# A change to a kernel

A Trainium2 kernel in raw Bass. Each change is traced through the code before it is run; then its result is given, and at the end why.

## The inputs

From the reference program:

~~~python
D_MODEL = 1024
BATCH = 1
SEQ = 256
DEPTH = 2
HEAD_DIM = 64
MOBA_HEADS = 8
MOBA_BLOCK = 256
MOBA_TOPK = 3
MOBA_Q_CHUNK = 32
SSM_D_INNER = D_MODEL
SSM_HEADDIM = 64
SSM_HEADS = SSM_D_INNER // SSM_HEADDIM
SSM_GROUPS = 4
SSM_STATE = 128
SSM_CONV = 4
SSM_CHUNK = 128
DT_MIN = 0.001
DT_MAX = 0.1
A_INIT_MAX = 16.0
DIL_HEADS = D_MODEL // HEAD_DIM
DIL_BRANCHES = ((128, 1), (512, 4), (2048, 16))
DIL_BLOCK = 128
REL_BUCKETS = 32
REL_MAX_DIST = 2048
REL_HEADS = max(MOBA_HEADS, DIL_HEADS)
FFN_DENSE = 2816
N_EXPERTS = 8
MOE_TOPK = 2
FFN_EXPERT = 3584
DEEPNORM_ALPHA = (2.0 * DEPTH) ** 0.25
DEEPNORM_BETA = (8.0 * DEPTH) ** -0.25
LN_EPS = 1e-5
RMS_EPS = 1e-5
N_EVEN = (DEPTH + 1) // 2
N_ODD = DEPTH // 2
MOBA_W = MOBA_HEADS * HEAD_DIM
SSM_BC = SSM_GROUPS * SSM_STATE
SSM_XBC = SSM_D_INNER + 2 * SSM_BC
EVEN_SPLITS = (MOBA_W, 2 * MOBA_W, 3 * MOBA_W, 3 * MOBA_W + SSM_D_INNER, 3 * MOBA_W + SSM_D_INNER + SSM_XBC)
EVEN_MIX = MOBA_W + SSM_D_INNER
~~~

The reference program's inputs, by name, type and shape:

~~~text
x: float32 [1, 256, 1024]
rel_bias: float32 [32, 16]
ln_mix_g: float32 [2, 1024]
ln_mix_b: float32 [2, 1024]
ln_ffn_g: float32 [2, 1024]
ln_ffn_b: float32 [2, 1024]
even_w_in: float32 [1, 1024, 4624]
even_conv_w: float32 [1, 4, 2048]
even_conv_b: float32 [1, 2048]
even_dt_bias: float32 [1, 16]
even_A_log: float32 [1, 16]
even_D: float32 [1, 16]
even_norm_g: float32 [1, 1024]
even_w_out: float32 [1, 1536, 1024]
ffn_w_in: float32 [1, 1024, 5632]
ffn_w_down: float32 [1, 2816, 1024]
odd_w_qkv: float32 [1, 1024, 3072]
odd_w_out: float32 [1, 1024, 1024]
moe_router: float32 [1, 1024, 8]
moe_w_in: float32 [1, 8, 1024, 7168]
moe_w_down: float32 [1, 8, 3584, 1024]
~~~

## The kernel

This version passes the check below. Parts that the changes do not touch are left out, as marked.

~~~python
import math
from contextlib import ExitStack, contextmanager
import numpy as np
import concourse.bass as bass
from concourse import mybir
F32 = mybir.dt.float32
F32R = mybir.dt.float32r
BF16 = mybir.dt.bfloat16
ALU = mybir.AluOpType
ACT = mybir.ActivationFunctionType
AX_X = mybir.AxisListType.X
P = 128
# ... lines 13 to 17 left out
EH = 8
OH = 16
# ... lines 20 to 37 left out
C_ID, C_UP, C_ONE, C_SU, C_JROW, C_REV, C_IDX, C_IDX8 = 0, 128, 256, 384, 512, 640, 768, 776
C_W = 784
def shape_constants():
# ... lines 41 to 44 left out
    c[:, C_ONE:C_ONE + P] = 1.0
# ... lines 46 to 91 left out
def trunk(nc, x, rel_bias, ln_mix_g, ln_mix_b, ln_ffn_g, ln_ffn_b, even_w_in, even_conv_w,
          even_conv_b, even_dt_bias, even_A_log, even_D, even_norm_g, even_w_out,
          ffn_w_in, ffn_w_down, odd_w_qkv, odd_w_out, moe_router, moe_w_in, moe_w_down,
          const_in, hot_in, out):
    with ExitStack() as ctx:
        def sb(name, shape, dt=F32):
            return ctx.enter_context(nc.sbuf_tensor(name, shape, dt))
        def sem(name):
            return ctx.enter_context(nc.semaphore(name))
        raw = sb("raw", [P, RAW, UNIT])
        w_hi = sb("w_hi", [P, CUT, UNIT], F32R)
        w_lo = sb("w_lo", [P, CUT, UNIT], F32R)
        t_hi = sb("t_hi", [P, 12 * SEQ], F32R)
        t_lo = sb("t_lo", [P, 12 * SEQ], F32R)
        aT_hi = sb("aT_hi", [P, 512], F32R)
        aT_lo = sb("aT_lo", [P, 512], F32R)
        xn = sb("xn", [P, TT, D])
        con = sb("con", [P, C_W])
        zt = sb("zt", [P, 512], BF16)
        arena = sb("arena", [P, 17200])
        rel33 = sb("rel33", [BUCKETS + 1, OH])
        pcol = sb("pcol", [P, 80])
        w_dt = sb("w_dt", [P, KC, SH])
        hpar = sb("hpar", [P, 3, SH])
        dts = sb("dts", [P, 8, TT * SH])
        heads_first = dts[:, :, :].rearrange("p a b -> p (a b)")
        acs = sb("acs", [P, TT, SH])
        rmx = sb("rmx", [P, 2, 4])
        rneg = sb("rneg", [P, 2, 4])
        rsum = sb("rsum", [P, TT, OH])
        rinv = sb("rinv", [P, TT, OH])
        stat = sb("stat", [P, TT, 2, 6])
        mv = sb("mv", [P, TT, 2])
        rstd = sb("rstd", [P, TT, 3])
        gss = sb("gss", [P, 3, TT * SG])
        rout = sb("rout", [P, KC, NE])
        lg = sb("lg", [P, 10, TT * NE])
        l1 = sb("l1", [P, 8, TT])
# ... lines 130 to 135 stand in the diff
        ident = con[:, C_ID:C_ID + P]
        upper = con[:, C_UP:C_UP + P]
        upper_ones = con[:, C_UP:C_UP + 2 * P]
        ones = con[:, C_ONE:C_ONE + P]
        strict = con[:, C_SU:C_SU + P]
        jrow = con[:, C_JROW:C_JROW + P]
        rev = con[:, C_REV:C_REV + P]
        PADW = SEQ + CONV - 1
        xp = area(0, XBC_T * PADW).rearrange("p (c s) -> p c s", c=XBC_T)
        cv = area(4144, XBC_T * SEQ).rearrange("p (c s) -> p c s", c=XBC_T)
        zs = area(8240, TT * D).rearrange("p (t c) -> p t c", t=TT)
        v_e = area(10288, TT * 512).rearrange("p (t c) -> p t c", t=TT)
        kT_e = area(11312, 4 * SEQ).rearrange("p (c s) -> p c s", c=4)
        F_e = area(12336, EH * SEQ).rearrange("p (h s) -> p h s", h=EH)
        mix_e = area(12336, TT * 1536).rearrange("p (t c) -> p t c", t=TT)
        hot = arena[0:BUCKETS + 1, 12336:12336 + 1024].rearrange("p (l s) -> p l s", l=2)
        crow = arena[0:80, 16432:16560]
        tbs = arena[0:OH, 13360:14384].rearrange("p (l s) -> p l s", l=2)
        qz_e = area(14384, EH * SEQ).rearrange("p (h s) -> p h s", h=EH)
        normg = area(15408, D)
        work_e = area(8240, 2048)
        XP_HALF = 4 * PADW
        xs = [area(XP_HALF * h, TT * 512).rearrange("p (t c) -> p t c", t=TT) for h in range(2)]
        xdt = area(2 * XP_HALF, TT * D).rearrange("p (t c) -> p t c", t=TT)
        decay = area(10288, 4 * 384).rearrange("p (b h s) -> p b h s", b=2, h=2)
        cbm = area(16432, 768).rearrange("p (b s) -> p b s", b=2)
        gb = area(12288, 2 * D).rearrange("p (g c) -> p g c", g=2)
        F_o = area(0, OH * SEQ).rearrange("p (h s) -> p h s", h=OH)
        qz_o = area(4096, OH * SEQ).rearrange("p (h s) -> p h s", h=OH)
        kT_o = area(8192, 8 * SEQ).rearrange("p (c s) -> p c s", c=8)
        v_o = area(10240, TT * D).rearrange("p (t c) -> p t c", t=TT)
        work_o = area(14336, 2048)
        mix_o = area(4096, TT * D).rearrange("p (t c) -> p t c", t=TT)
        a_sb = area(14336, 512)
        s_sb = area(14848, 512)
        acc = area(0, TT * D).rearrange("p (t c) -> p t c", t=TT)
        Pm = area(2048, TT * P).rearrange("p (t j) -> p t j", t=TT)
        y_hi = t_hi[:, 1024:2048]
# ... lines 174 to 183 left out
        ps = ctx.enter_context(nc.psum_tensor("ps", [P, 8, 512], F32))
# ... lines 185 to 200 left out
        tr_ps = sem("tr_ps")
        tr_hi = sem("tr_hi")
        tr_lo = sem("tr_lo")
        proj_ps = sem("proj_ps")
        proj_sb = sem("proj_sb")
# ... lines 206 to 234 left out
        mix_sb = sem("mix_sb")
        wout_ps = sem("wout_ps")
        ln_var = sem("ln_var")
        ln_sd = sem("ln_sd")
        x_new = sem("x_new")
        dve_seq = sem("dve_seq")
        ln_seq = sem("ln_seq")
        h_ps = sem("h_ps")
        s_act = sem("s_act")
        a_dve = sem("a_dve")
        aT_ps = sem("aT_ps")
        aT_h = sem("aT_h")
        aT_l = sem("aT_l")
        rt_ps = sem("rt_ps")
        rt_dve = sem("rt_dve")
        rt_act = sem("rt_act")
        pm_sb = sem("pm_sb")
        ga_ps = sem("ga_ps")
        xg_h = sem("xg_h")
        xg_l = sem("xg_l")
        pmT_ps = sem("pmT_ps")
        pmT_sb = sem("pmT_sb")
        down_ps = sem("down_ps")
        yh = sem("yh")
        yl = sem("yl")
        sc_ps = sem("sc_ps")
        sc_add = sem("sc_add")
        zeroed = sem("zeroed")
        done = sem("done")
        G8 = 6
        EVEN = [("k", 512), ("q", 0), ("v", 1024), ("x", 3584), ("x", 4096),
                ("x", 2560), ("x", 3072), ("z", 1536), ("z", 2048)]
        CONV_BLOCKS = [2, 3, 0, 1]
        ODD = [("k", 1024), ("q", 0), ("v", 2048), ("k", 1536), ("q", 512), ("v", 2560)]
        PIECES = {"v": 2, "z": 2, "k": 2, "q": 4, "x": 2}
        pieces = [PIECES[k] for k, _ in EVEN + ODD]
        pieces_by = [sum(pieces[:n + 1]) for n in range(len(pieces))]
        TRANSPOSED = "kqx"
        def groups(heads):
# ... lines 274 to 286 stand in the diff
        def bank_of(n):
            return 2 if n in (len(EVEN) - 2, len(EVEN) - 1) else 2 * (n % 2)
        block = ctx.enter_context(nc.Block())
        @block.sync
        def _(sp):
            unit = Tally()
            def load(src, chunks):
                slot = unit.n % RAW
                if unit.started(RAW - 1) and (unit.loops or unit.n >= RAW):
                    sp.wait_ge(lo_done, unit.at(RAW - 1))
                dst = raw[:, slot, :].rearrange("p (k n) -> p k n", k=chunks)
                sp.dma_start(dst, src).then_inc(raw_in[slot], 16)
                unit.up()
            sp.dma_start(con[:, :], const_in[:, :]).then_inc(x_in[0], 16)
            for t in range(TT):
                sp.dma_start(xn[:, t, :], x[0, t * P:t * P + P, :]).then_inc(x_in[t], 16)
            w_in = even_w_in[0].rearrange("(k p) n -> p k n", p=P)
            c0 = EVEN[0][1]
            for part, done_in in enumerate((first_in, raw_in[0])):
                sp.dma_start(raw[:, 0, 1024 * part:1024 * part + 1024].rearrange("p (k n) -> p k n", k=2),
                             w_in[:, 2 * part:2 * part + 2, c0:c0 + 512]).then_inc(done_in, 16)
            unit.up()
            for n, (_, c0) in enumerate(EVEN):
                for half in range(0 if n else 1, 2):
                    load(w_in[:, 4 * half:4 * half + 4, c0:c0 + 512], 4)
            w_o = even_w_out[0].rearrange("(k p) n -> p k n", p=P)
            for u in range(6):
                load(w_o[:, 2 * u:2 * u + 2, :], 2)
            f_in = ffn_w_in[0].rearrange("(k p) n -> p k n", p=P)
            f_dn = ffn_w_down[0].rearrange("(k p) n -> p k n", p=P)
            def ffn_in(c):
                load(f_in[:, :, bass.ds(c, 256)], KC)
                load(f_in[:, :, bass.ds(c + FFN, 256)], KC)
            ffn_in(0)
            with rounds(sp, (FFN_STEPS - 1) // 2, {unit: 6}) as i:
                for j in range(2):
                    ffn_in(i * 512 + (j + 1) * 256)
                    load(f_dn[:, bass.ds(i * 4 + j * 2, 2), :], 2)
            load(f_dn[:, 2 * (FFN_STEPS - 1):2 * FFN_STEPS, :], 2)
            w_qkv = odd_w_qkv[0].rearrange("(k p) n -> p k n", p=P)
            for _, c0 in ODD:
# ... lines 328 to 360 left out
        def _(pool):
# ... lines 362 to 384 left out
            pool.wait_ge(tr_hi, TR_BEFORE[3])
# ... lines 386 to 393 left out
        def _(act):
            unit = Tally()
            def hi():
                n = unit.n
                turn = 16 * (n // RAW + 1)
                for i, k in unit.loops:
                    turn = i * (16 * k // RAW) + turn
                act.wait_ge(raw_in[n % RAW], turn)
                if unit.loops or n >= CUT:
                    act.wait_ge(w_used, unit.at(CUT - 1))
                act.activation(w_hi[:, n % CUT, :], raw[:, n % RAW, :], ACT.Copy).then_inc(hi_done, 1)
                unit.up()
            def transposed_hi(n):
                for j, b in enumerate(TR_BANKS[n]):
                    c = TR_CHUNK[n] + 2 * j
                    act.wait_ge(tr_ps, TR_BEFORE[n] + j + 1)
                    act.activation(mT_hi[:, c:c + 2, :].rearrange("p c s -> p (c s)"), ps[:, b, :], ACT.Copy).then_inc(tr_hi, 1)
            def project_evac(n):
                kind, c0 = (EVEN + ODD)[n]
                even = n < len(EVEN)
                act.wait_ge(proj_ps, n + 1)
                for b in range(2):
                    src = ps[:, bank_of(n) + b, :]
                    if kind == "z":
                        act.activation(zs[:, b, c0 - 1536:c0 - 1024], src, ACT.Silu).then_inc(proj_sb, 1)
                    elif kind == "v":
                        at = c0 - (1024 if even else 2048)
                        act.activation((v_e if even else v_o)[:, b, at:at + 512], src, ACT.Copy).then_inc(proj_sb, 1)
                    elif kind == "k":
                        at = (c0 - (512 if even else 1024)) // P + 2 * b
                        act.activation((kT_e if even else kT_o)[:, at:at + 2, :], src.rearrange("p (c s) -> p c s", c=2), ACT.Copy).then_inc(proj_sb, 1)
                    elif kind == "x":
                        at = (c0 - 2560) // P + 2 * b
                        act.activation(xp[:, at:at + 2, CONV - 1:], src.rearrange("p (c s) -> p c s", c=2), ACT.Copy).then_inc(proj_sb, 1)
                    else:
                        if b == 0:
                            act.wait_ge(set_up, 4 if even else 5)
                        h0 = 2 * (c0 // P + 2 * b)
                        q = qz_e if even else qz_o
                        for s in range(2):
                            rows = slice(HD * s, HD * s + HD)
                            act.activation(q[rows, h0 + s:h0 + s + 3:2, :], src[rows, :].rearrange("p (c s) -> p c s", c=2), ACT.Copy).then_inc(proj_sb, 1)
            def silu_conv(i):
                c = 4 * CONV_BLOCKS[i // 2] + 2 * (i % 2)
                act.wait_ge(conv_raw, i + 1)
                act.activation(cv[:, c:c + 2, :], cv[:, c:c + 2, :], ACT.Silu).then_inc(conv_act, 1)
            def attention(heads, work, first, s_banks, t_banks):
                pT = work[:, 1024:2048].rearrange("p (b s) -> p b s", b=2)
                p = work[:, 0:1024].rearrange("p (b s) -> p b s", b=2)
                gs = groups(heads)
                def exps(g):
                    t, hs = gs[g]
                    act.wait_ge(neg_max, first + g + 1)
                    if g >= 2:
                        act.wait_ge(pT_ps, first + g - 1)
                    w = 512 // len(hs)
                    for m, h in enumerate(hs):
                        act.activation(p[:, g % 2, m * w:(m + 1) * w], ps[:, s_banks[g % len(s_banks)], m * w:(m + 1) * w], ACT.Exp,
                                       bias=rneg[:, g % 2, m:m + 1], scale=QSCALE,
                                       accum_out=rsum[:, t, h:h + 1]).then_inc(p_sb, 1)
                def turned(g):
                    act.wait_ge(pT_ps, first + g + 1)
                    if g >= 2:
# ... lines 457 to 462 stand in the diff
            def decays(q):
                act.wait_ge(seg_sb, q + 1)
                act.activation(decay[:, q % 2, :, :], decay[:, q % 2, :, :], ACT.Exp).then_inc(dec_sb, 1)
            transposed_hi(0)
            act.wait_ge(first_in, 16)
            act.activation(w_hi[:, 0, 0:1024], raw[:, 0, 0:1024], ACT.Copy).then_inc(first_hi, 1)
            act.wait_ge(raw_in[0], 16)
            act.activation(w_hi[:, 0, 1024:2048], raw[:, 0, 1024:2048], ACT.Copy).then_inc(hi_done, 1)
            unit.up()
            hi()
            exps, turned = attention(EH, work_e, 0, [4], [5])
            for u in range(UNITS_EVEN + 1):
                if u == 16:
                    project_evac(7)
                hi()
                if u % 2 == 0 and 2 <= u and u != 16:
                    if u == 8:
                        act.wait_ge(set_up, 4)
                    project_evac(u // 2 - 1)
                if u == 5:
                    act.wait_ge(dt_dve, 1)
                    act.activation(dts[:, 2, :], dts[:, 1, :], ACT.Exp).then_inc(dt_act, 1)
                    act.activation(hpar[:, 1, :], hpar[:, 1, :], ACT.Exp).then_inc(dt_act, 1)
                if 1 <= u - ATT_FROM <= len(groups(EH)):
                    turned(u - ATT_FROM - 1)
                if 0 <= u - ATT_FROM < len(groups(EH)):
                    exps(u - ATT_FROM)
                if u == 6:
                    act.wait_ge(dt_dve, 2)
                    act.activation(dts[:, 4, :], dts[:, 3, :], ACT.Ln).then_inc(dt_act, 1)
                if u == SSD_FROM:
                    transposed_hi(1)
                if 9 <= u < 15:
# ... lines 496 to 504 stand in the diff
                    act.wait_ge(gate_sb, 2 * half + t + 1)
                    for g in range(2 * half, 2 * half + 2):
                        if n_sq:
                            act.wait_ge(sq_act, n_sq)
                        act.activation(cv[:, 0, :], mix_e[:, t, 512 + 256 * g:768 + 256 * g], ACT.Square,
                                       accum_out=gss[:, 2, SG * t + g:SG * t + g + 1]).then_inc(sq_act, 1)
                        n_sq += 1
            act.wait_ge(dt_dve, 5)
            act.activation(gss[:, 1, :], gss[:, 0, :], ACT.Sqrt).then_inc(dt_act, 1)
            transposed_hi(2)
            for _ in range(3):
                hi()
            norm_root(0, 0)
            hi()
            hi()
            norm_root(0, 1)
            transposed_hi(3)
            h_c, a_c, t_c = Tally(), Tally(), Tally()
            def ffn_silu():
                act.wait_ge(h_ps, h_c.up())
                if a_c.started():
                    act.wait_ge(a_dve, a_c.at())
                a_c.up()
                act.activation(s_sb, ps[:, 4, :], ACT.Silu).then_inc(s_act, 1)
            def ffn_hi(first=False):
                act.wait_ge(a_dve, a_c.at())
                if not first:
                    act.wait_ge(w_used, unit.at(1))
                act.activation(aT_hi[:, :], a_sb, ACT.Copy).then_inc(aT_h, 1)
            def act_turned():
                act.wait_ge(aT_ps, t_c.up())
                act.activation(aT_hi[:, :], ps[:, 2, :], ACT.Copy).then_inc(aT_h, 1)
            hi()
            ffn_silu()
            ffn_hi(first=True)
            with rounds(act, (FFN_STEPS - 1) // 2, {unit: 6, h_c: 2, a_c: 2}):
                for _ in range(2):
                    hi()
                    hi()
                    ffn_silu()
                    hi()
                    ffn_hi()
            hi()
            hi()
            norm_root(1, 0)
            norm_root(1, 1)
            transposed_hi(4)
            exps, turned = attention(OH, work_o, G8, [4], [5])
            for u in range(2 * len(ODD)):
                hi()
                if u >= 2 and u % 2 == 0:
                    project_evac(len(EVEN) + u // 2 - 1)
                if u > ODD_FROM:
                    turned(u - ODD_FROM - 1)
# ... lines 559 to 570 stand in the diff
            exps(10)
            turned(10)
            exps(11)
            hi()
# ... lines 575 to 582 stand in the diff
            act.activation(l1[:, 5, :], l1[:, 4, :], ACT.Exp).then_inc(rt_act, 1)
            ga_c, yd_c = Tally(), Tally()
            def gathered():
                for b in range(2):
                    act.wait_ge(ga_ps, ga_c.up())
                    act.activation(xg_hi[:, 4 * b:4 * b + 4, :].rearrange("p c j -> p (c j)"), ps[:, 6 + b, :], ACT.Copy).then_inc(xg_h, 1)
            def out_parts():
                act.wait_ge(down_ps, yd_c.up())
                for b in range(2):
                    act.activation(y_hi[:, 512 * b:512 * b + 512], ps[:, 4 + b, :], ACT.Copy, scale=cj[:, 0:1]).then_inc(yh, 1)
            def silu():
                act.wait_ge(h_ps, h_c.up())
                act.wait_ge(a_dve, a_c.at())
                a_c.up()
                h_c.up()
                act.activation(s_sb, ps[:, 0, :], ACT.Silu).then_inc(s_act, 1)
            def expert(last=False):
                out_parts()
                hi()
                hi()
                silu()
                hi()
                hi()
                act_turned()
                with rounds(act, FE_STEPS - 1, {unit: 6, h_c: 2, a_c: 1, t_c: 1}):
                    hi()
                    hi()
                    silu()
                    for _ in range(4):
                        hi()
                    act_turned()
                gathered()
                if not last:
                    hi()
                    hi()
            act.wait_ge(zeroed, 2)
            gathered()
            act.wait_ge(rt_dve, 5)
            all_but_last = act.value_load(runs[0:1, 1:2], min_val=NE - 1, max_val=NE * ROUNDS - 1)
# ... lines 622 to 625 left out
            norm_root(3, 0)
            norm_root(3, 1)
        @block.vector
        def _(dve):
# ... lines 630 to 637 left out
            def lo():
                n = unit.n
                unit.up()
                dve.wait_ge(hi_done, unit.at())
                dve.tensor_tensor(w_lo[:, n % CUT, :], raw[:, n % RAW, :], w_hi[:, n % CUT, :].bitcast(F32), ALU.subtract).then_inc(lo_done, 1)
            def transposed_lo(n):
                for j, b in enumerate(TR_BANKS[n]):
                    c = TR_CHUNK[n] + 2 * j
                    dve.wait_ge(tr_hi, TR_BEFORE[n] + j + 1)
                    dve.tensor_tensor(mT_lo[:, c:c + 2, :].rearrange("p c s -> p (c s)"), ps[:, b, :],
                                      mT_hi[:, c:c + 2, :].rearrange("p c s -> p (c s)").bitcast(F32),
                                      ALU.subtract).then_inc(tr_lo, 1)
            def conv(i):
                tiles = [4 * CONV_BLOCKS[i // 2] + 2 * (i % 2) + c for c in range(2)]
                dve.wait_ge(proj_sb, pieces_by[3 + i // 2])
                for c in tiles:
                    mine(dve.tensor_scalar(cv[:, c, :], xp[:, c, 0:SEQ], pcol[:, c:c + 1], pcol[:, 64 + c:65 + c], ALU.mult, ALU.add))
                for k in range(1, CONV):
                    settle()
                    for c in tiles:
                        ins = dve.scalar_tensor_tensor(out=cv[:, c, :], in0=xp[:, c, k:k + SEQ], scalar=pcol[:, 16 * k + c:16 * k + c + 1],
                                                       in1=cv[:, c, :], op0=ALU.mult, op1=ALU.add)
                        if k == CONV - 1 and c == tiles[-1]:
                            ins.then_inc(conv_raw, 1)
                        else:
                            mine(ins)
            def attention(heads, work, first, s_banks, banks):
                gs = groups(heads)
                def maxima(g):
                    t, hs = gs[g]
                    dve.wait_ge(s_ps, first + g + 1)
                    if g >= 2:
                        dve.wait_ge(p_sb, exps[g - 2])
                    mine(dve.tensor_reduce(rmx[:, g % 2, 0:len(hs)], ps[:, s_banks[g % len(s_banks)], :].rearrange("p (h s) -> p h s", h=len(hs)), AX_X, ALU.max))
                    settle()
                    dve.tensor_scalar(rneg[:, g % 2, 0:len(hs)], rmx[:, g % 2, 0:len(hs)], -QSCALE, None, ALU.mult).then_inc(neg_max, 1)
                base = 0 if heads == EH else EXPS_EVEN
                exps, n = [], base
                for t, hs in gs:
                    n += len(hs)
                    exps.append(n)
                def finish(r=0):
                    dve.wait_ge(p_sb, exps[G8 * r + G8 - 1])
                    mine(dve.reciprocal(rinv[:, :, 8 * r:8 * r + 8], rsum[:, :, 8 * r:8 * r + 8]))
                    settle()
                    dve.wait_ge(pv_ps, first + G8 * r + G8)
# ... lines 684 to 689 left out
                return maxima, finish
# ... lines 691 to 799 left out
            def gated(half):
                dve.wait_ge(xs_sb, 2 * half + 2)
                dve.wait_ge(y_ps, 4 * half + 4)
                dve.wait_ge(proj_sb, pieces_by[7 + half])
                for t in range(TT):
                    y = mix_e[:, t, 512 + 512 * half:1024 + 512 * half]
                    mine(dve.tensor_tensor(y, ps[:, Y_BANKS[half][t], :], xs[half][:, t, :], ALU.add))
                    settle()
                    dve.tensor_tensor(y, y, zs[:, t, 512 * half:512 * half + 512], ALU.mult).then_inc(gate_sb, 1)
            transposed_lo(0)
            dve.wait_ge(first_hi, 1)
            dve.tensor_tensor(w_lo[:, 0, 0:1024], raw[:, 0, 0:1024], w_hi[:, 0, 0:1024].bitcast(F32), ALU.subtract).then_inc(first_lo, 1)
            unit.up()
            dve.wait_ge(hi_done, 1)
            dve.tensor_tensor(w_lo[:, 0, 1024:2048], raw[:, 0, 1024:2048], w_hi[:, 0, 1024:2048].bitcast(F32), ALU.subtract).then_inc(lo_done, 1)
            lo()
            maxima, finish = attention(EH, work_e, 0, [4], 6)
            n_groups = len(groups(EH))
            for u in range(UNITS_EVEN + 1):
                s = u - ATT_FROM
                if u == 4:
                    dve.wait_ge(tab_ps, 1)
                    dve.tensor_copy(tbs, ps[0:OH, 6:8, :]).then_inc(tab_sb, 1)
                    dve.tensor_copy(pcol[:, :], ps[:, 5, 0:80]).then_inc(tab_sb, 1)
                    dve.wait_ge(dt_ps, 1)
                    dve.tensor_copy(heads_first[0:SH, :], ps[0:SH, 4, 0:SEQ]).then_inc(turned_sb, 1)
                if u == SSD_FROM - 1:
                    dve.wait_ge(acs_ps, 1)
                    dve.tensor_copy(acs[:, :, :].rearrange("p t h -> p (t h)"), ps[:, 5, 0:TT * SH]).then_inc(acs_sb, 1)
                    finish()
                if 0 <= s < n_groups:
                    maxima(s)
                if u == 14:
                    dve.wait_ge(acs_sb, 1)
                    differences(0)
                    masked_cb(0)
                    transposed_lo(1)
                    lo()
                    times_cb(0)
                    differences(1)
                elif u == 15:
                    times_cb(1)
                    x_rows(0)
                    lo()
# ... lines 844 to 853 stand in the diff
                    masked_cb(2)
                    x_rows(1)
                elif u == 17:
                    times_cb(4)
                    differences(5)
                    lo()
                    times_cb(5)
                    masked_cb(3)
                    differences(6)
                elif u == 18:
                    times_cb(6)
                    differences(7)
                    gated(0)
                    times_cb(7)
                    lo()
                else:
                    lo()
                if 8 <= u < 14:
                    if u == 8:
                        dve.wait_ge(tab_sb, 2)
                    conv(u - 8)
                if u == 0:
                    dve.wait_ge(con_in, 128)
                    small_parts(w_dt[:, :, :].rearrange("p k h -> p (k h)"), aT_hi[:, 0:KC * SH], aT_lo[:, 0:KC * SH], wdt_cut)
                if u == 5:
                    softplus_a()
                if u == 6:
                    softplus_b()
                if u == 7:
                    softplus_c()
            gated(1)
            gw = D // SG
            dve.wait_ge(sq_act, TT * SG)
            dve.tensor_scalar(gss[:, 0, :], gss[:, 2, :], 1.0 / gw, EPS, ALU.mult, ALU.add).then_inc(dt_dve, 2)
            dve.wait_ge(dt_act, 4)
            mine(dve.reciprocal(gss[:, 2, :], gss[:, 1, :]))
            settle()
            dve.wait_ge(par_in, 16)
            dve.wait_ge(gate_sb, 2 * TT)
            for t in range(TT):
                for g in range(SG):
                    y = mix_e[:, t, 512 + gw * g:512 + gw * g + gw]
                    ins = dve.scalar_tensor_tensor(out=y, in0=y, scalar=gss[:, 2, SG * t + g:SG * t + g + 1], in1=normg[:, gw * g:gw * g + gw],
                                                   op0=ALU.mult, op1=ALU.mult)
                    if g % 2:
                        ins.then_inc(mix_sb, 1)
                    else:
                        mine(ins)
            transposed_lo(2)
            for _ in range(3):
                lo()
            layer_norm(0, *from_psum(0), between=lo)
            transposed_lo(3)
            dve.wait_ge(con_in, 144)
            small_parts(rout[:, :, :].rearrange("p k e -> p (k e)"), r_hi, r_lo, rout_cut)
            h_c, s_c, t_c = Tally(), Tally(), Tally()
            def ffn_gate():
                dve.wait_ge(s_act, s_c.up())
                dve.wait_ge(h_ps, h_c.up())
                dve.tensor_tensor(a_sb, s_sb, ps[:, 5, :], ALU.mult).then_inc(a_dve, 1)
            def act_lo(src):
                dve.wait_ge(aT_h, t_c.up())
                dve.tensor_tensor(aT_lo[:, :], src, aT_hi[:, :].bitcast(F32), ALU.subtract).then_inc(aT_l, 1)
            lo()
            lo()
            ffn_gate()
            act_lo(a_sb)
            with rounds(dve, (FFN_STEPS - 1) // 2, {unit: 6, s_c: 2, h_c: 2, t_c: 2}):
                for _ in range(2):
                    lo()
                    lo()
                    ffn_gate()
                    lo()
                    act_lo(a_sb)
            lo()
            layer_norm(1, *from_psum(1))
            transposed_lo(4)
# ... lines 931 to 944 stand in the diff
            finish(1)
            transposed_lo(6)
            dve.memset(cj[:, :], 0.0).then_inc(zeroed, 1)
            dve.memset(PmT.bitcast(F32), 0.0).then_inc(zeroed, 1)
            mine(dve.memset(acc, 0.0))
            lo()
            layer_norm(2, *from_psum(2))
            transposed_lo(7)
            lo()
            idx = con[:, C_IDX:C_IDX + NE].rearrange("p (o e) -> p o e", o=1).to_broadcast([P, TT, NE])
            idx8 = con[:, C_IDX8:C_IDX8 + NE].rearrange("p (o e) -> p o e", o=1).to_broadcast([P, TT, NE])
            def L(n):
                return lg[:, n, :].rearrange("p (t e) -> p t e", t=TT)
            def wide(n):
                return l1[:, n, :].rearrange("p (t o) -> p t o", o=1).to_broadcast([P, TT, NE])
            dve.wait_ge(rt_ps, 1)
            dve.tensor_copy(heads_first[0:NE, :], ps[0:NE, 4, 0:SEQ]).then_inc(turned_sb, 1)
            dve.wait_ge(rt_ps, 2)
            mine(dve.tensor_copy(lg[:, 0, :], ps[:, 4, SEQ:SEQ + TT * NE]))
            settle()
            for k in range(2):
                mine(dve.tensor_reduce(l1[:, k, :], L(k), AX_X, ALU.max))
                settle()
                mine(dve.tensor_tensor(L(4), L(k), wide(k), ALU.is_equal))
                settle()
                mine(dve.scalar_tensor_tensor(out=L(5), in0=L(4), scalar=-float(NE), in1=idx8, op0=ALU.mult, op1=ALU.add))
                settle()
                mine(dve.tensor_reduce(l1[:, 2 + k, :], L(5), AX_X, ALU.min))
                settle()
                mine(dve.tensor_tensor(L(2 + k), idx, wide(2 + k), ALU.is_equal))
                settle()
                if k == 0:
                    mine(dve.scalar_tensor_tensor(out=L(1), in0=L(2), scalar=-3.0e38, in1=L(0), op0=ALU.mult, op1=ALU.add))
                    settle()
            dve.tensor_tensor(l1[:, 4, :], l1[:, 1, :], l1[:, 0, :], ALU.subtract).then_inc(rt_dve, 1)
            mine(dve.tensor_tensor(L(6), L(2), L(3), ALU.add))
            settle()
            dve.tensor_copy(L(7), L(6)).then_inc(rt_dve, 1)
# ... lines 983 to 1039 left out
            def expert(last=False):
                out_parts()
                lo()
                lo()
                add_back()
                lo()
                gate()
                lo()
# ... lines 1048 to 1053 left out
                with rounds(dve, FE_STEPS - 1, {unit: 6, s_c: 1, h_c: 2, t_c: 1}):
                    lo()
                    lo()
                    lo()
                    gate()
                    lo()
                    lo()
                    lo()
                    act_lo(ps[:, 2, :])
                gathered()
                if not last:
                    lo()
                    lo()
# ... lines 1067 to 1077 left out
        def _(pe):
# ... lines 1079 to 1092 left out
            def parts_ready(n, kc):
                if kc % 2 == 0:
                    pe.wait_ge(tr_lo, TR_BEFORE[n] + kc // 2 + 1)
            def turn_parts(n, src, col0=0, ready=None):
                for t in range(TT):
                    for j, b in enumerate(TR_BANKS[n]):
# ... lines 1099 to 1105 left out
            def project(n, fresh=None, before=None):
                kind = (EVEN + ODD)[n][0]
                b0 = bank_of(n)
                for half in range(2):
                    for j in range(4 if kind in TRANSPOSED else 2):
                        if before:
                            before(2 * n + half, j)
                        if j == 0:
                            if half == 0 and n >= 2:
                                pe.wait_ge(proj_sb, pieces_by[n - 1 if bank_of(n - 1) == b0 else n - 2])
# ... lines 1116 to 1121 left out
                        for k in range(4):
# ... lines 1123 to 1127 left out
                            if kind in TRANSPOSED:
# ... lines 1129 to 1137 left out
            def attention(heads, first, work, s_banks, t_banks, banks):
# ... lines 1139 to 1145 left out
                exps, n = [], 0 if heads == EH else sum(len(hs) for _, hs in groups(EH))
                for t, hs in gs:
                    n += len(hs)
                    exps.append(n)
                def logits(g):
                    t, hs = gs[g]
                    if g >= len(s_banks):
                        pe.wait_ge(p_sb, exps[g - len(s_banks)])
# ... lines 1154 to 1159 left out
                def turn(g):
                    pe.wait_ge(p_sb, exps[g])
# ... lines 1162 to 1229 left out
            def attention_step(u):
                s = u - ATT_FROM
                if s == 0:
                    pe.wait_ge(tab_sb, 2)
                    pe.wait_ge(dt_dve, 1)
                    pe.wait_ge(set_up, 3)
                    pe.wait_ge(proj_sb, pieces_by[1])
                    pe.wait_ge(F_in, 16)
                if s < n_groups:
                    logits(s)
                if 1 <= s <= n_groups:
                    turn(s - 1)
                if s == 2:
                    pe.wait_ge(proj_sb, pieces_by[2])
                if s >= 2:
                    values(s - 2)
            def x_rows(half):
                pe.wait_ge(conv_act, 6 + 2 * half)
                if half == 0:
                    pe.wait_ge(tr_lo, TR_BEFORE[2])
                else:
                    pe.wait_ge(proj_sb, pieces_by[6])
# ... lines 1252 to 1284 left out
            def ssd_step(u, part):
                step = 2 * (u - SSD_FROM) + part
# ... lines 1287 to 1304 left out
            for n in range(len(EVEN)):
                before = None
                if n == 2:
                    def before(u, part):
                        if (u, part) == (5, 0):
                            to_tokens(SH, 1, dt_ps)
                if ATT_FROM <= 2 * n < SSD_FROM:
                    def before(u, part):
                        if part == 0:
# ... lines 1314 to 1316 left out
                            attention_step(u)
# ... lines 1318 to 1324 left out
            pe.wait_ge(proj_sb, pieces_by[len(EVEN) - 1])
# ... lines 1326 to 1351 left out
                            ins = mm3(ps[:, bank, j * SEQ:j * SEQ + SEQ], w[0][:, kc, cols], w[1][:, kc, cols], xT_hi[:, kc, :], xT_lo[:, kc, :],
                                      start=(j == 0 and kc == 0))
                    ins.then_inc(w_used, 1)
                mm(ps[:, 4, 0:2], zt[:, 0:P], zt[:, 0:2]).then_inc(h_ps, 1)
            def ffn_down(last=False):
                pe.wait_ge(aT_l, t_c.up())
                slot = arrive()
                w = [a[:, slot, :].rearrange("p (k n) -> p k n", k=2) for a in (w_hi, w_lo)]
                for t in range(TT):
                    for k in range(2):
                        toks = slice(k * SEQ + t * P, k * SEQ + t * P + P)
                        for half in range(2):
                            cols = slice(512 * half, 512 * half + 512)
                            ins = mm3(ps[:, 2 * t + half, :], aT_hi[:, toks], aT_lo[:, toks], w[0][:, k, cols], w[1][:, k, cols])
                    if last and t == 0:
                        ins.then_inc(wout_ps, 1)
                ins.then_inc(w_used, 1)
            ffn_up(fresh=3)
            for b in range(4):
                mm(ps[:, b, :], zt[:, 0:P], zt[:, :], start=True)
            with rounds(pe, (FFN_STEPS - 1) // 2, {unit: 6, t_c: 2, a_c: 2}):
                for _ in range(2):
                    ffn_up()
                    ffn_down()
            ffn_down(last=True)
            mm(ps[:, 2, 0:2], zt[:, 0:P], zt[:, 0:2]).then_inc(wout_ps, 1)
            turn_x(4, TT)
            logits, turn, values = attention(OH, G8, work_o, [4], [5], 6)
            def attention_step(s):
                if s == 0:
                    pe.wait_ge(proj_sb, pieces_by[len(EVEN) + 1])
                    pe.wait_ge(F_in, 32)
                if s == 2:
                    pe.wait_ge(proj_sb, pieces_by[len(EVEN) + 2])
                if s == G8:
                    pe.wait_ge(proj_sb, pieces_by[-2])
                if s < 2 * G8:
                    logits(s)
# ... lines 1390 to 1417 stand in the diff
            turn_x(7, 2 * TT)
            pe.wait_ge(rout_cut, 2)
            w = [a.rearrange("p (k e) -> p k e", k=KC) for a in (r_hi, r_lo)]
            for kc in range(KC):
                parts_ready(7, kc)
                ins = mm3(ps[0:NE, 4, 0:SEQ], w[0][:, kc, :], w[1][:, kc, :], xT_hi[:, kc, :], xT_lo[:, kc, :], start=(kc == 0))
            ins.then_inc(rt_ps, 1)
            to_tokens(NE, 2, rt_ps)
            pe.wait_ge(rt_dve, 2)
            mm(ps[:, 5, 0:NE], strict, lg[:, 7, 0:NE], start=True)
            mm(ps[:, 5, NE:2 * NE], ones, lg[:, 7, 0:NE])
            mm(ps[:, 5, NE:2 * NE], strict, lg[:, 7, NE:2 * NE])
            mm(ps[:, 5, 2 * NE:3 * NE], ones, lg[:, 7, 0:NE])
            mm(ps[:, 5, 2 * NE:3 * NE], ones, lg[:, 7, NE:2 * NE]).then_inc(rt_ps, 1)
            pm_c, xg_c, y_c, pt_c, sa_c, se_c = Tally(), Tally(), Tally(), Tally(), Tally(), Tally()
            def gather():
                pe.wait_ge(pm_sb, pm_c.up(2))
                for b in range(2):
                    for c in range(4):
                        kc = 4 * b + c
                        for t in range(TT):
                            ins = mm(ps[:, 6 + b, c * P:c * P + P], xn[:, t, kc * P:kc * P + P], Pm[:, t, :], start=(t == 0))
                    ins.then_inc(ga_ps, 1)
            def up(bank):
                for half in range(2):
                    slot = arrive()
                    w = [a[:, slot, :].rearrange("p (k n) -> p k n", k=4) for a in (w_hi, w_lo)]
                    for k in range(4):
                        kc = 4 * half + k
                        ins = mm3(ps[:, bank, :], xg_hi[:, kc, :], xg_lo[:, kc, :], w[0][:, k, :], w[1][:, k, :], start=(kc == 0))
                    ins.then_inc(w_used, 1)
                mm(ps[:, bank, 0:2], zt[:, 0:P], zt[:, 0:2]).then_inc(h_ps, 1)
            def turn():
                pe.wait_ge(a_dve, a_c.at())
                for c in range(4):
                    ins = pe.transpose(ps[:, 2, c * P:c * P + P], a_sb[:, c * P:c * P + P], ident)
                ins.then_inc(aT_ps, 1)
            def down():
# ... lines 1456 to 1529 left out
~~~

## The check

Each version is built for the chip and then run in the instruction-level simulator with its race detector on. The run must end, and the outputs must be finite and agree with the reference within bounds. A version can fail by a data race, a semaphore race, a deadlock, NaN or inf, wrong values, a read of memory that it has not written, or a refusal by the build. The simulator fills memory that was never written with NaN and refuses most reads of bytes that still belong to an earlier tile.

## Change 1, to the kernel above

~~~diff
--- before.py
+++ after.py
@@ -130,6 +130,7 @@
         rot = sb("rot", [P, NE, 4])
         rtm = sb("rtm", [P, NE, 4])
         cj = sb("cj", [P, 1])
+        warm = sb("warm", [P, 2])
         runs = sb("runs", [1, 2], mybir.dt.int32)
         def area(at, n, **kw):
             return arena[:, at:at + n]
@@ -274,13 +275,13 @@
             return [g for r in range(0, heads, 8)
                     for g in [(0, list(range(r + h, r + h + 4))) for h in range(0, 8, 4)]
                     + [(1, list(range(r + h, r + h + 2))) for h in range(0, 8, 2)]]
-        TR_BANKS = [[4, 5, 6, 7], [4, 5], [0, 1, 4, 5], [4, 5, 0, 1], [4, 5, 6, 7], [0, 1], [4, 5], [4, 5, 6, 7]]
+        TR_BANKS = [[4, 5, 6, 7], [4, 5], [0, 1, 4, 5], [4, 5, 0, 1], [4, 5, 6, 7], [2, 3], [4, 5], [4, 5, 6, 7]]
         TR_BEFORE = [sum(len(b) for b in TR_BANKS[:n]) for n in range(9)]
         TR_CHUNK = [0, 8, 0, 0, 0, 0, 4, 0]
         OUT_BANKS = [[2, 3, 6, 7], [0, 1, 2, 3], [0, 1, 2, 3]]
         Y_BANKS = [[4, 5], [0, 1]]
         SSD_STEPS = {14: [0, 1], 15: [2], 16: [3, 4], 17: [5, 6], 18: [7]}
-        ODD_FROM = 5
+        ODD_FROM = 4
         UNITS_EVEN = 2 * len(EVEN)
         ATT_FROM = 6
         SSD_FROM = 14
@@ -457,6 +458,8 @@
                         act.wait_ge(pv_ps, first + g - 1)
                     act.activation(pT[:, g % 2, :], ps[:, t_banks[g % len(t_banks)], :], ACT.Copy).then_inc(pT_sb, 1)
                 return exps, turned
+            def root_table(n):
+                act.activation(warm[:, n:n + 1], con[:, C_ONE:C_ONE + 1], ACT.Sqrt)
             def norm_root(n, t):
                 act.wait_ge(ln_var, TT * n + t + 1)
                 act.activation(rstd[:, t, 1:2], rstd[:, t, 0:1], ACT.Sqrt).then_inc(ln_sd, 1)
@@ -496,9 +499,11 @@
                     silu_conv(u - 9)
                 for q in SSD_STEPS.get(u, ()):
                     decays(q)
-                if u == 15:
-                    silu_conv(6)
-                    silu_conv(7)
+                    if q == 2:
+                        silu_conv(6)
+                    if q == 3:
+                        silu_conv(7)
+            root_table(0)
             n_sq = 0
             for half in range(2):
                 for t in range(TT):
@@ -559,12 +564,10 @@
                 if u >= ODD_FROM:
                     exps(u - ODD_FROM)
             project_evac(len(EVEN) + len(ODD) - 1)
-            turned(6)
-            exps(7)
-            hi()
             turned(7)
             exps(8)
             transposed_hi(5)
+            hi()
             turned(8)
             exps(9)
             turned(9)
@@ -575,8 +578,9 @@
             turned(11)
             transposed_hi(6)
             hi()
+            root_table(1)
+            norm_root(2, 0)
             hi()
-            norm_root(2, 0)
             norm_root(2, 1)
             transposed_hi(7)
             act.wait_ge(rt_dve, 1)
@@ -844,10 +848,10 @@
                     differences(2)
                     masked_cb(1)
                     conv(6)
-                    conv(7)
                 elif u == 16:
                     times_cb(2)
                     differences(3)
+                    conv(7)
                     lo()
                     times_cb(3)
                     differences(4)
@@ -931,14 +935,13 @@
             lo()
             maxima, finish = attention(OH, work_o, G8, [4], 6)
             for u in range(2 * len(ODD)):
+                lo()
                 if u >= ODD_FROM:
                     maxima(u - ODD_FROM)
-                lo()
-            maxima(7)
             finish(0)
-            lo()
             maxima(8)
             transposed_lo(5)
+            lo()
             for g in (9, 10, 11):
                 maxima(g)
             lo()
@@ -1390,28 +1393,31 @@
                 if 1 <= s <= 2 * G8:
                     turn(s - 1)
                 if s == G8 + 2:
-                    pe.wait_ge(proj_sb, pieces_by[-1])
                     pe.wait_ge(att_sb, 4)
                     turn_parts(5, mix_o)
+                    pe.wait_ge(proj_sb, pieces_by[-1])
                 if s >= 2:
                     values(s - 2)
             def with_projection(u, part):
-                if part == 0 and u - UNITS_EVEN >= ODD_FROM:
+                middle = 2 if ODD[(u - UNITS_EVEN) // 2][0] in TRANSPOSED else 1
+                if part == middle and u - UNITS_EVEN >= ODD_FROM:
                     attention_step(u - UNITS_EVEN - ODD_FROM)
             for n in range(len(EVEN), len(EVEN) + len(ODD)):
                 project(n, fresh=4 if n == len(EVEN) else None, before=with_projection)
-            for s in range(2 * len(ODD) - ODD_FROM, G8 + 4):
-                attention_step(s)
-            pe.wait_ge(tr_lo, TR_BEFORE[6])
-            s = G8 + 4
+            s = 2 * len(ODD) - ODD_FROM
+            attention_step(s)
+            s += 1
             for u in range(2):
                 slot = arrive()
                 for t in range(TT):
+                    if (u, t) == (0, 1):
+                        pe.wait_ge(tr_lo, TR_BEFORE[6])
                     ins = out_products(2, 5, slot, u, t)
                     if t == 1:
                         ins.then_inc(w_used, 1)
                     attention_step(s)
                     s += 1
+            attention_step(s)
             pe.wait_ge(att_sb, 6)
             turn_parts(6, mix_o, col0=512)
             project_out(2, 6, range(2, 4), before=4)
~~~

### Trace

1. The diff, hunk by hunk.
 - New SBUF tensor `warm` [P,2].
 - `TR_BANKS[5]` goes from [0,1] to [2,3]; `ODD_FROM` from 5 to 4.
 - New `root_table(n)`: an ACT Sqrt of `con` into `warm`. It is called after the even loop and before `norm_root(2, 0)`.
 - ACT: `silu_conv(6)` follows `decays(2)`, and `silu_conv(7)` follows `decays(3)`, now at u=16.
 - ACT odd tail: one `turned`/`exps` pair goes into the loop, and one `hi()` moves behind `transposed_hi(5)`. `norm_root(2,0)` moves ahead of a `hi()`.
 - DVE: `conv(7)` moves to u=16, `lo()` goes before `maxima` in the odd loop, and the tail is reordered.
 - PE: attention steps move to mid-unit, the `proj_sb` and `tr_lo` waits move, and the step numbering of the tail changes.

2. `warm`: does it fit, and is its source written? RAW and CUT are not printed, but `{unit: 6}` with slots `n % RAW` and `n % CUT` needs both to divide 6. Take the largest plausible pair, 6 and 3, with 8 KiB units (four chunks of 512 fp32). Then raw 49152, w_hi and w_lo 49152 (three 8 KiB slots would be 24576 each), t 24576, aT 4096, xn 8192, con 3136, zt 1024, arena 68800: 208128 bytes. The printed small tensors come to about 4020, giving 212148 against about 212992 (208 KiB). Eight more bytes fit.
 The source, `con[:, C_ONE:C_ONE + 1]`, is loaded once at the start with `x_in[0]`. ACT has long since consumed transposes made with `ident` from that same load. The two calls write different columns, and no printed line reads `warm`. The operands are legal fp32 SBUF operands.

3. `conv(7)` and `silu_conv(7)`. ACT at u=16: `project_evac(7)`, `hi()`, `decays(3)` (seg_sb 4), `silu_conv(7)` (conv_raw 8), `decays(4)`. DVE at u=16: `times_cb(2)`, `differences(3)`, `conv(7)`, `lo()`, `times_cb(3)`.
 `decays(3)` needs `differences(3)`, which stands before `conv(7)`. `times_cb(3)` needs `decays(3)`, which stands before `silu_conv(7)`. No cycle lies between these two engines.

4. Does anything overwrite the input of `conv(7)` earlier? It reads xp tiles 6 and 7. `xs[1]` starts at 1036 and covers tiles 4 to 7, but DVE `x_rows(1)` writes it at the end of u=16, after `conv(7)`. `xdt` starts at 2072, past them.
 The PE reader is guarded by `pe.wait_ge(conv_act, 6 + 2 * half)`, which is 8 for half 1. The step of `ssd_step` that issues it is left out. If it came before unit 15 ended there would be a cycle through `project_evac(7)`; no printed line shows that.

5. How far ahead do ACT and DVE cut units? ACT in the even phase: unit 0, `hi()`, 19 in the loop, 3 more = 24 = 18+6. Then two, one, the rounds (6 each) and two more follow. FFN units number 2+6R+1, so the odd loop begins two ahead: iteration u cuts odd unit u+2. Units 2 to 13 fall in the loop, 14 after `transposed_hi(5)`, 15 after `exps(11)`.
 A first suspicion was that PE's second `arrive()` in the tail (unit 13) needs the `hi()` behind `exps(11)`, while `logits(11)` comes only afterwards. The count closes it: unit 13 is cut at u=11.

6. Odd loop, first trips. PE step 0 is in unit 4, part 1 ("v" has two parts). It waits `pieces_by[10]`, from `project_evac(10)` in ACT iteration 4, after the `hi()` of unit 6. That `hi()` waits `w_used` at n-(CUT-1). With CUT 3 this means unit 3 done, which is true. With CUT 2 it would mean unit 4 done, and the step would hang. CUT's line is left out; three slots agree with a lead of two and with the nearly full SBUF of step 2, but this is inference.
 DVE iteration 4: `lo()`, then `maxima(0)` on s_ps 7 from PE step 0. ACT `exps(0)` follows. PE step 1 in unit 5 needs p_sb from it. No cycle.

7. Middle trip. Step 2 is in unit 6, part 2: it waits `pieces_by[11]`, evacuated in ACT iteration 6 before `turned(1)`. It then needs `exps(1)` from iteration 5 and pT_sb of `turned(0)`. Step 6 is in unit 10: `pieces_by[13]` comes from `project_evac(13)` in iteration 10, ahead of `turned(5)`. Step 7 is in unit 11: `logits(7)`, `turn(6)`, `values(5)`.

8. Tail. PE step 8: `logits(8)` and `turn(7)` use `exps(7)`, now in ACT iteration 11. Then `att_sb` 4 comes from `finish(0)`, which needs pv_ps 12 (`values(5)`, step 7). DVE runs `maxima(7)`, `finish(0)`, `maxima(8)`, `transposed_lo(5)`. ACT runs `project_evac(14)`, `turned(7)`, `exps(8)`, `transposed_hi(5)`. Each wait is met by a step already issued.
 `finish(0)` writes `mix_o` over qz heads 0, 1, 4 and 5, all read by groups 0 to 5, which are finished.

9. Banks 2 and 3. Projection 13 used them (`2 * (13 % 2)`), and its evacuation is waited at step 6 with `pieces_by[-2]`, index 13. Hence `turn_parts(5)` may precede `pieces_by[-1]`, which guards banks 0 and 1 (projection 14) before the t=0 product. The t=1 product enters banks 2 and 3 after `pe.wait_ge(tr_lo, TR_BEFORE[6])`, which follows both readers. The Trainium skill's PSUM page makes a bank shared by two engines a collision, and these waits order it.
 The overwritten mT chunks 0 to 3 were read by the projections; PE completes matmuls in program order, and `tr_ps` comes after them.

10. Is the t=0 product at u=0 ordered behind mT's writes? The blanket `tr_lo` wait no longer precedes it, and the body of `out_products` is left out. It is passed the turn number 5, and `project_out(2, 6, …)` follows `turn_parts(6)` with no printed wait, so a per-chunk `parts_ready` inside is the evident reading.

11. Step count: 8, then 9, 10, 11, 12 in the loop, then 13, which runs `values(11)`. `finish(1)` is reached. The `hi()` after `exps(11)` needs unit 12 done; that unit's t=1 product precedes step 11. The number of `hi()` and `lo()` calls is unchanged.

12. `norm_root(2,0)` before a `hi()`: DVE's `lo()` ahead of `layer_norm(2)` uses the `hi()` kept before `root_table(1)`. The later `hi()` needs only old units done. The waits on ln_var stay in order.

13. No failure is found on the printed lines. The riskiest new access is the reuse of banks 2 and 3 for turn 5, closed by `pieces_by[-2]` at step 6 and by the `tr_lo` wait at (0, 1). What remains open is the unseen CUT, `out_products` and `ssd_step`. The forecast is that the version passes.

Verdict before the run: it passes the check (chance of passing: 77 in 100).

### Result

The version passed the check.

## Why change 1 passed

A near version failed with a data race:

~~~text
PsumBankConflict: PSUM bank conflict (core 0): PE WRITE(ps) and the earlier Activation READ(ps) both use PSUM bank 3, partitions 0-31, and nothing orders them: the earlier instruction is Activation instruction #239 and engine PE is only synchronized with Activation instructions through #238.
Prior Instruction I-1005 : ACT Activation wait:S[tr_ps]>=20 out=[dt.float32r@t_hi_set+512:[[3072, 128], [1, 512]]] in=[dt.float32@ps_set+1536:[[4096, 128], [1, 512]], 0, 1, 0] func=ActivationFunctionType.Copy  update:S[tr_hi]++1
[cut]
~~~

From that version to this one:

~~~diff
--- before.py
+++ after.py
@@ -1411,4 +1411,6 @@
                 slot = arrive()
                 for t in range(TT):
+                    if (u, t) == (0, 1):
+                        pe.wait_ge(tr_lo, TR_BEFORE[6])
                     ins = out_products(2, 5, slot, u, t)
                     if t == 1:
~~~

The easiest place to break was the t=1 output product of the first tail unit. Change 1 moved turn 5 to banks 2 and 3 (`TR_BANKS[5]`), and `OUT_BANKS[2]` is `[0, 1, 2, 3]`, so t=1 most plausibly writes banks 2 and 3 (the body of `out_products` is left out). The same change removed the blanket `pe.wait_ge(tr_lo, TR_BEFORE[6])` before the loop.

The kept line is that wait, now under `if (u, t) == (0, 1)`. `TR_BEFORE[6]` is 4+2+4+4+4+2 = 20. DVE raises `tr_lo` to 20 only after `tr_hi` 20, that is after ACT's copy out of bank 3, and after its own read of it.

The near version lacks just that `if` and its wait. Its message names ACT's read waiting `tr_ps` >= 20, input at `ps_set+1536`, which is 3 × 512: bank 3, the second copy of `transposed_hi(5)`. PE was synchronized through #238, likely the first copy, which fits a wait for `tr_lo` 19 on chunks 0 and 1. So PE's write to bank 3 was unordered.

The deciding rule, from the message and the Trainium skill's PSUM page, is that two engines on one bank and quadrant must be ordered.

On a chip. No chip run of this version is shown, and a pass in the simulator leaves that open.

The trace in hindsight. Step 9 decided it: it placed the t=1 product in banks 2 and 3 and named the `tr_lo` wait that "follows both readers"; the near run shows the conflict on bank 3 when that wait is gone. Step 10 rested on the left-out body of `out_products`; the message, with PE synchronized through #238 but not #239, makes its per-chunk wait likely. Steps 2 and 6 assumed RAW and CUT, and step 4 left the place of `x_rows(1)` in `ssd_step` open. The pass settles that there is no space refusal by the build and, in the simulator, no hang there, and a CUT of 2 is excluded by step 6's own argument.

To carry over. When a transpose's PSUM banks are moved onto those of a following product and a blanket wait becomes finer, check that the first write to each bank waits for the last reader of that bank, not merely for the chunks the product consumes.
